# Hybrid recurrent and windowed-attention layer with gated MLP and decode tokens

A Trainium2 kernel in Tile, and a series of changes to it. Each change is traced through the code, then its result is given.

The kernel runs one hybrid layer over 2,048 prompt tokens and 8 decode tokens, cut into the four column blocks of `SUBS`. For each block it projects the normalised input, runs a gated linear recurrence in `rec_chunk` and windowed attention in `attn_item` (with `decode` for the 8 extra tokens), and writes the mixed result to the DRAM tile `hs`; a second stage then runs the gated MLP in two groups. The matrix products of `mm3` split each operand into a high and a low `F32R` part and accumulate three matmuls in PSUM, while the scalar, vector and GpSimd engines do the elementwise work. All tiles come from tagged pools, Tile adds the waits for tile accesses and slot turns, and `at(t)` only sets scheduling priorities. `ap1` has one buffer per tag, and most of the `decode` tiles borrow tags of `rec_chunk` such as `xc`, `xch`, `xcl`, `ra`, `ia` and `gt`.

## The inputs

The reference program's inputs, by name, type and shape:

~~~text
x_prompt: float32 [1, 2048, 1024]
x_sample: float32 [8, 1, 1024]
cache_k_win: float32 [1, 8, 128, 2, 64]
cache_v_win: float32 [1, 8, 128, 2, 64]
state_conv: float32 [1, 8, 3, 512]
state_h: float32 [1, 8, 512]
norm1_g: float32 [1, 1024]
w_in: float32 [1, 1024, 1792]
conv_w: float32 [1, 4, 512]
conv_b: float32 [1, 512]
gate_a_w: float32 [1, 8, 64, 64]
gate_a_b: float32 [1, 512]
gate_x_w: float32 [1, 8, 64, 64]
gate_x_b: float32 [1, 512]
lru_lambda: float32 [1, 512]
attn_sinks: float32 [1, 8]
rec_norm_g: float32 [1, 512]
attn_norm_g: float32 [1, 512]
w_out: float32 [1, 1024, 1024]
norm2_g: float32 [1, 1024]
w_gate: float32 [1, 1024, 2816]
w_up: float32 [1, 1024, 2816]
w_down: float32 [1, 2816, 1024]
final_norm_g: float32 [1024]
~~~

## The kernel

This version passes the check below.

~~~python
from contextlib import ExitStack, contextmanager
import concourse.bass as bass
from concourse import mybir
F32 = mybir.dt.float32
F32R = mybir.dt.float32r
AF = mybir.ActivationFunctionType
ALU = mybir.AluOpType
AX = mybir.AxisListType
P = 128
D = 1024
KD = D // P
SEQ = 2048
NB = 8
NTOK = SEQ + NB
DREC = 512
CR = DREC // P
DFF = 2816
NF = DFF // P
HD = 64
G = 4
EPS = 1e-6
NEG = -3.0e38
SCALE = 0.125
GELU_C = 0.7978845608028654
SUBS = [(0, 520, [(0, 260), (260, 260)], 104, 5)] + [
    (520 + 512 * i, 512, [(0, 512)], 128, 4) for i in range(3)
]
GROUPS = [[0, 1], [2, 3]]
TM = 520
TG = 1032
U_IP, U_OP, U_F = 6.2, 5.4, 10.5
T_IP = [10.0, 98.0, 230.0, 362.0]
T_OP = [186.0, 318.0, 450.0, 500.0]
T_B = [545.0, 545.0 + 22 * 3 * U_F + 20]
ORDER = [0, 4, 1, 5, 2, 6, 3, 7, 8, 9, 10, 11, 12, 13]
V_G1, V_RG, V_AG, V_G2, V_GF = 0, 8, 12, 16, 24
V_CW, V_CB, V_AB, V_XB, V_LAM, V_SK, V_SKC = 32, 48, 52, 56, 60, 64, 72
NV = 73
def hybrid_step(tc, xT, vecs, cst, gatew, win, wout, wgate, wup, wdown, kT, vC, ck, cv, sconv, sh0,
                yT, pkT, pvT, pconv, phs, skw, svw, sconv_o, sh_o):
    nc = tc.nc
    with ExitStack() as ctx:
        E = ctx.enter_context
        cp = E(tc.tile_pool(name="cp", bufs=1))
        rwp = E(tc.tile_pool(name="rwp", bufs=3))
        wp = E(tc.tile_pool(name="wp", bufs=4))
        xsp = E(tc.tile_pool(name="xsp", bufs=2))
        accp = E(tc.tile_pool(name="accp", bufs=2))
        sqp = E(tc.tile_pool(name="sqp", bufs=2))
        bcp = E(tc.tile_pool(name="bcp", bufs=3))
        bigp = E(tc.tile_pool(name="bigp", bufs=16))
        dp = E(tc.tile_pool(name="dp", bufs=1, space=bass.MemoryType.DRAM))
        ps_acc = E(tc.tile_pool(name="ps_acc", bufs=3, space=bass.MemoryType.PSUM))
        ps_s = E(tc.tile_pool(name="ps_s", bufs=2, space=bass.MemoryType.PSUM))
        ps_t = E(tc.tile_pool(name="ps_t", bufs=1, space=bass.MemoryType.PSUM))
        ps_o = E(tc.tile_pool(name="ps_o", bufs=1, space=bass.MemoryType.PSUM))
        ps_m = E(tc.tile_pool(name="ps_m", bufs=1, space=bass.MemoryType.PSUM))
        def acc_tile(name):
            return ps_acc.tile([P, 512], F32, tag="acc", name=name)
        def s_tile(name):
            return ps_s.tile([P, 512], F32, tag="s", name=name)
        def t_tile(name):
            return ps_t.tile([P, 512], F32, tag="t", name=name)
        def o_tile(name):
            return ps_o.tile([P, 512], F32, tag="o", name=name)
        def m_tile(name):
            return ps_m.tile([P, 512], F32, tag="m", name=name)
        vec = cp.tile([P, NV], F32, name="vec")
        nc.scalar.dma_start(vec, vecs)
        cs = cp.tile([P, 384], F32, name="cs")
        nc.scalar.dma_start(cs, cst)
        ident = cs[:, 0:P]
        mask = cs[:, P:P + 256]
        ones = cp.tile([P, P], F32, name="ones")
        nc.vector.memset(ones, 1.0)
        avg = cp.tile([P, 2], F32, name="avg")
        nc.vector.memset(avg[:, 0:1], 1.0 / D)
        nc.vector.memset(avg[:, 1:2], 1.0 / DREC)
        nhalf = cp.tile([P, 8], F32, name="nhalf")
        nc.vector.memset(nhalf, -0.5)
        rs2 = cp.tile([P, 4, 5], F32, name="rs2")
        hs = dp.tile([P, KD, NTOK], F32, name="hs")
        nc.gpsimd.dma_start(skw[:, 0:127, :], ck)
        nc.gpsimd.dma_start(svw[:, 0:127, :], cv)
        nc.gpsimd.dma_start(sconv_o[:, :, 0:2, :], sconv[:, :, 1:3, :])
        def col(i):
            return vec[:, i:i + 1]
        @contextmanager
        def at(t):
            p = tc.cur_priority
            tc.cur_priority = int(t * 100)
            yield
            tc.cur_priority = p
        def split_weights(src, name, t, dst=None):
            ws = []
            for i in range(2):
                c = slice(i * 512, i * 512 + 512)
                raw = rwp.tile([P, 512], F32, tag="raw", name=f"raw_{name}_{i}")
                with at(t - 15):
                    nc.sync.dma_start(raw, src[:, c])
                w = dst[:, i] if dst is not None else wp.tile([P, 2, 512], F32R, tag="whl", name=f"w_{name}_{i}")
                with at(t - 8 + i * 2.5):
                    nc.vector.tensor_copy(w[:, 0, :], raw)
                    nc.gpsimd.tensor_tensor(w[:, 1, :], raw, w[:, 0, :].bitcast(F32), op=ALU.subtract)
                ws.append(w)
            return ws
        def mm3(out, ws, k, xh, xl, first, last):
            w, m0 = ws[k // 4], k % 4 * P
            wh, wl = w[:, 0, m0:m0 + P], w[:, 1, m0:m0 + P]
            nc.tensor.matmul(out, wh, xh, start=first, stop=False)
            nc.tensor.matmul(out, wh, xl, start=False, stop=False)
            nc.tensor.matmul(out, wl, xh, start=False, stop=last)
        def rstd_cols(acc, w, nt, which, out, name):
            ps = m_tile(f"st_{name}")
            for j in range(nt):
                nc.tensor.matmul(ps[:w, j:j + 1], acc[:, j * w:(j + 1) * w], avg[:, which:which + 1],
                                 start=True, stop=True)
            nc.vector.tensor_scalar(out, ps[:w, :nt], EPS, None, ALU.add)
            nc.gpsimd.tensor_tensor(out, out, nhalf[:w, :nt], op=ALU.pow)
        def row_bcast(cols, w, nt, diag, out, name):
            dv = diag[:w, :nt * w].rearrange("p (j i) -> p j i", j=nt)
            nc.gpsimd.tensor_tensor(
                dv,
                ident[:w, :w].unsqueeze(1).to_broadcast([w, nt, w]),
                cols.unsqueeze(2).to_broadcast([w, nt, w]),
                op=ALU.mult,
            )
            per = 512 // w
            for j0 in range(0, nt, per):
                jn = min(per, nt - j0)
                ps = m_tile(f"bc_{name}_{j0}")
                for j in range(jn):
                    nc.tensor.matmul(ps[:, j * w:(j + 1) * w], ones[:w, :], diag[:w, (j0 + j) * w:(j0 + j + 1) * w],
                                     start=True, stop=True)
                nc.scalar.copy(out[:, j0 * w:(j0 + jn) * w], ps[:, :jn * w])
        def stat_acc(pool_a, pool_s, src, T, name, t, n):
            acc = pool_a.tile([P, TM], F32, tag="acc", name=f"acc_{name}")
            for k in range(n):
                v = src(k)
                with at(t(k)):
                    if k == 0:
                        nc.scalar.square(acc[:, :T], v)
                    else:
                        sq = pool_s.tile([P, TM], F32, tag="sq", name=f"sq_{name}_{k}")
                        nc.scalar.square(sq[:, :T], v)
                        nc.gpsimd.tensor_tensor(acc[:, :T], acc[:, :T], sq[:, :T], op=ALU.add)
            return acc
        def hn_prep(s, t0, dt):
            c0, T, _, w, nt = SUBS[s]
            with at(t0 - 3):
                diag = sqp.tile([P, TM], F32, tag="sq", name=f"hd{s}")
                bc = bcp.tile([P, TM], F32, tag="bc", name=f"hbc{s}")
                row_bcast(rs2[:w, s, :nt], w, nt, diag, bc, f"h{s}")
            hn = []
            for k in range(KD):
                stg = xsp.tile([P, TM], F32, tag="xs", name=f"stg{s}_{k}")
                ht = bigp.tile([P, 2, TM], F32R, tag="big", name=f"hn{s}_{k}")
                with at(t0 + dt * k - 6):
                    nc.sync.dma_start(stg[:, :T], hs[:, k, c0:c0 + T])
                with at(t0 + dt * k):
                    nc.scalar.activation(ht[:, 0, :T], stg[:, :T], AF.Copy, scale=col(V_G2 + k))
                    nc.vector.scalar_tensor_tensor(ht[:, 1, :T], stg[:, :T], col(V_G2 + k),
                                                   ht[:, 0, :T].bitcast(F32), ALU.mult, ALU.subtract)
                hn.append(ht)
            state[s] = dict(hn=hn, bc=bc)
        state = {}
        with ExitStack() as actx:
            A = actx.enter_context
            ap1 = A(tc.tile_pool(name="ap1", bufs=1))
            ap2 = A(tc.tile_pool(name="ap2", bufs=2))
            gw = ap1.tile([P, 2, 2, 512], F32R, name="gw")
            hist = ap1.tile([P, CR, 3], F32, name="hist")
            nc.vector.memset(hist, 0.0)
            carry = ap1.tile([P, CR], F32, name="carry")
            nc.vector.memset(carry, 0.0)
            scv = ap1.tile([P, CR, 3, NB], F32, name="scv")
            nc.scalar.dma_start(scv, sconv)
            sh = ap1.tile([P, CR, NB], F32, name="sh")
            nc.scalar.dma_start(sh, sh0)
            KK = ap1.tile([P, 2, 640], F32R, name="KK")
            KL = ap1.tile([P, 640], F32R, name="KL")
            qraw = ap1.tile([P, G, TM], F32, name="qraw")
            rrec = ap1.tile([P, CR, TM], F32, name="rrec")
            ratt = ap1.tile([P, CR, TM], F32, name="ratt")
            sp = ap1.tile([P, 8, CR], F32, name="sp")
            c2 = ap1.tile([P, CR], F32, name="c2")
            nc2 = ap1.tile([P, CR], F32, name="nc2")
            hab = ap1.tile([P, CR], F32, name="hab")
            hxb = ap1.tile([P, CR], F32, name="hxb")
            nsk = ap1.tile([P, 9], F32, name="nsk")
            lam = vec[:, V_LAM:V_LAM + CR]
            def prologue():
                v = nc.vector
                v.tensor_scalar(hab, vec[:, V_AB:V_AB + CR], 0.5, None, ALU.mult)
                v.tensor_scalar(hxb, vec[:, V_XB:V_XB + CR], 0.5, None, ALU.mult)
                v.tensor_scalar(nsk, vec[:, V_SK:V_SK + 9], -1.0, None, ALU.mult)
                e, s, s2, t, u = sp[:, 0], sp[:, 1], sp[:, 2], sp[:, 3], sp[:, 4]
                v.tensor_scalar(u, lam, -1.0, None, ALU.mult)
                v.tensor_tensor(t, u, lam, ALU.min)
                nc.scalar.activation(e, t, AF.Exp)
                v.tensor_scalar(s, e, 2.0, None, ALU.add)
                v.reciprocal(s, s)
                v.tensor_tensor(s, s, e, ALU.mult)
                v.tensor_tensor(s2, s, s, ALU.mult)
                v.tensor_scalar(t, s2, 1.0 / 19.0, 1.0 / 17.0, ALU.mult, ALU.add)
                for n in (15, 13, 11, 9, 7, 5, 3, 1):
                    v.tensor_tensor(t, t, s2, ALU.mult)
                    v.tensor_scalar(t, t, 1.0 / n, None, ALU.add)
                v.tensor_tensor(t, t, s, ALU.mult)
                v.tensor_scalar(u, u, 0.0, None, ALU.max)
                v.scalar_tensor_tensor(t, t, 2.0, u, ALU.mult, ALU.add)
                v.tensor_scalar(c2, t, 4.0, None, ALU.mult)
                v.tensor_scalar(nc2, t, -4.0, None, ALU.mult)
            def prep(s):
                c0, T, nbl, w, nt = SUBS[s]
                t0 = 1.0 if s == 0 else T_IP[s] - 34
                dt = 1.0 if s == 0 else 3.0
                xn, xss = [], []
                for k in range(KD):
                    xs = xsp.tile([P, TM], F32, tag="xs", name=f"xs{s}_{k}")
                    with at(t0 + dt * k - 6):
                        nc.sync.dma_start(xs[:, :T], xT[:, k, c0:c0 + T])
                    xt = bigp.tile([P, 2, TM], F32R, tag="big", name=f"xn{s}_{k}")
                    with at(t0 + dt * k):
                        nc.scalar.activation(xt[:, 0, :T], xs[:, :T], AF.Copy, scale=col(V_G1 + k))
                        nc.vector.scalar_tensor_tensor(xt[:, 1, :T], xs[:, :T], col(V_G1 + k),
                                                       xt[:, 0, :T].bitcast(F32), ALU.mult, ALU.subtract)
                    xn.append(xt)
                    xss.append(xs)
                    if k == 0:
                        acc = accp.tile([P, TM], F32, tag="acc", name=f"xacc{s}")
                    with at(t0 + dt * k + 0.5):
                        if k == 0:
                            nc.scalar.square(acc[:, :T], xs[:, :T])
                        else:
                            sq = sqp.tile([P, TM], F32, tag="sq", name=f"xsq{s}_{k}")
                            nc.scalar.square(sq[:, :T], xs[:, :T])
                            nc.gpsimd.tensor_tensor(acc[:, :T], acc[:, :T], sq[:, :T], op=ALU.add)
                with at(t0 + dt * KD):
                    cols = ap1.tile([P, 5], F32, tag="xcols", name=f"xcols{s}")
                    rstd_cols(acc[:, :T], w, nt, 0, cols[:w, :nt], f"x{s}")
                    diag = sqp.tile([P, TM], F32, tag="sq", name=f"xdiag{s}")
                    bc = bcp.tile([P, TM], F32, tag="bc", name=f"xbc{s}")
                    row_bcast(cols[:w, :nt], w, nt, diag, bc, f"x{s}")
                state[s] = dict(xn=xn, bc=bc)
            def evict(s, u, dst):
                _, T, nbl, _, _ = SUBS[s]
                t = T_IP[s] + U_IP * ORDER.index(u)
                w = split_weights(win[u], f"in{s}_{u}", t)
                xn, bc = state[s]["xn"], state[s]["bc"]
                for i, (n0, nn) in enumerate(nbl):
                    ps = acc_tile(f"ip{s}_{u}_{i}")
                    with at(t + i * U_IP / 2):
                        for k in range(KD):
                            mm3(ps[:, :nn], w, k, xn[k][:, 0, n0:n0 + nn], xn[k][:, 1, n0:n0 + nn],
                                k == 0, k == KD - 1)
                    with at(t - 4):
                        nc.vector.tensor_tensor(dst[:, n0:n0 + nn], ps[:, :nn], bc[:, n0:n0 + nn], ALU.mult)
                return t + U_IP
            def rt(tag, name):
                return ap1.tile([P, TM], F32, tag=tag, name=name)
            def rec_chunk(s, c):
                _, T, nbl, _, _ = SUBS[s]
                xr = ap2.tile([P, TM + 3], F32, tag="xr", name=f"xr{s}_{c}")
                with at(T_IP[s]):
                    nc.gpsimd.tensor_copy(xr[:, 0:3], hist[:, c, :])
                t = evict(s, c, xr[:, 3:])
                with at(t):
                    nc.gpsimd.tensor_copy(hist[:, c, :], xr[:, 512:515])
                    cw = [col(V_CW + c * 4 + j) for j in range(4)]
                    xc = rt("xc", f"xc{s}_{c}")
                    nc.scalar.activation(xc[:, :512], xr[:, 0:512], AF.Identity, bias=col(V_CB + c), scale=cw[0])
                    if T > 512:
                        nc.scalar.activation(xc[:, 512:T], scv[:, c, 0, :], AF.Identity, bias=col(V_CB + c),
                                             scale=cw[0])
                    for j in (1, 2, 3):
                        n = T if j == 3 else 512
                        nc.vector.scalar_tensor_tensor(xc[:, :n], xr[:, j:j + n], cw[j], xc[:, :n],
                                                       ALU.mult, ALU.add)
                        if T > 512 and j < 3:
                            nc.vector.scalar_tensor_tensor(xc[:, 512:T], scv[:, c, j, :], cw[j], xc[:, 512:T],
                                                           ALU.mult, ALU.add)
                    if T > 512:
                        nc.scalar.dma_start(sconv_o[:, c, 2, :], xr[:, 515:515 + NB])
                    xch = ap1.tile([P, TM], F32R, tag="xch", name=f"xch{s}_{c}")
                    xcl = ap1.tile([P, TM], F32R, tag="xcl", name=f"xcl{s}_{c}")
                    nc.scalar.copy(xch[:, :T], xc[:, :T])
                    nc.vector.tensor_tensor(xcl[:, :T], xc[:, :T], xch[:, :T].bitcast(F32), ALU.subtract)
                ra = rt("ra", f"ra{s}_{c}")
                ia = rt("ia", f"ia{s}_{c}")
                with at(t + 6):
                    for gi, (dst, hb) in enumerate(((ra, hab), (ia, hxb))):
                        for n0, nn in nbl:
                            ps = m_tile(f"g{s}_{c}_{gi}_{n0}")
                            mm3(ps[:, :nn], [gw[:, 0], gw[:, 1]], gi * 4 + c, xch[:, n0:n0 + nn], xcl[:, n0:n0 + nn],
                                True, True)
                            nc.scalar.activation(dst[:, n0:n0 + nn], ps[:, :nn], AF.Tanh, bias=hb[:, c:c + 1],
                                                 scale=0.5)
                    ix = ap2.tile([P, TM], F32, tag="ix", name=f"ix{s}_{c}")
                    nc.vector.scalar_tensor_tensor(ix[:, :T], ia[:, :T], 1.0, xc[:, :T], ALU.add, ALU.mult)
                    a = ap2.tile([P, TM], F32, tag="a", name=f"a{s}_{c}")
                    q2 = ap2.tile([P, TM], F32, tag="q2", name=f"q2{s}_{c}")
                    nc.scalar.activation(a[:, :T], ra[:, :T], AF.Exp, bias=nc2[:, c:c + 1], scale=nc2[:, c:c + 1])
                    nc.scalar.activation(ra[:, :T], ra[:, :T], AF.Tanh, bias=c2[:, c:c + 1], scale=c2[:, c:c + 1])
                    nc.scalar.square(q2[:, :T], a[:, :T])
                    nc.vector.scalar_tensor_tensor(q2[:, :T], q2[:, :T], 1.0, ra[:, :T], ALU.add, ALU.mult)
                with at(T_IP[s] + U_IP * ORDER.index(c | 1) + 26):
                    nc.scalar.activation(q2[:, :T], q2[:, :T], AF.Sqrt)
                    nc.vector.scalar_tensor_tensor(ix[:, :T], q2[:, :T], 0.5, ix[:, :T], ALU.mult, ALU.mult)
                    h = q2
                    nc.vector.tensor_tensor_scan(h[:, :512], a[:, :512], ix[:, :512],
                                                 carry[:, c:c + 1], ALU.mult, ALU.add)
                    nc.gpsimd.tensor_copy(carry[:, c:c + 1], h[:, 511:512])
                    if T > 512:
                        nc.vector.tensor_tensor(h[:, 512:T], a[:, 512:T], sh[:, c, :], ALU.mult)
                        nc.vector.tensor_tensor(h[:, 512:T], h[:, 512:T], ix[:, 512:T], ALU.add)
                        nc.scalar.dma_start(sh_o[:, c, :], h[:, 512:T])
                gr = rrec[:, c, :]
                t = evict(s, 4 + c, gr)
                gt = rt("gt", f"gt{s}_{c}")
                with at(t + 4):
                    nc.scalar.square(gt[:, :T], gr[:, :T])
                    nc.vector.tensor_scalar(gt[:, :T], gt[:, :T], 0.044715, 1.0, ALU.mult, ALU.add)
                    nc.gpsimd.tensor_tensor(gt[:, :T], gt[:, :T], gr[:, :T], op=ALU.mult)
                    nc.scalar.activation(gt[:, :T], gt[:, :T], AF.Tanh, scale=GELU_C)
                    nc.vector.scalar_tensor_tensor(gr[:, :T], gt[:, :T], 1.0, gr[:, :T], ALU.add, ALU.mult)
                with at(T_IP[s] + U_IP * ORDER.index(c | 1) + 32):
                    nc.vector.scalar_tensor_tensor(gr[:, :T], gr[:, :T], 0.5, h[:, :T], ALU.mult, ALU.mult)
            def group_norm(s, raw, gcol, k0, name, t):
                _, T, _, w, nt = SUBS[s]
                acc = stat_acc(accp, sqp, lambda c: raw[:, c, :T], T, f"{name}{s}", lambda k: t, CR)
                with at(t):
                    cols = ap1.tile([P, 5], F32, tag=f"{name}cols", name=f"{name}cols{s}")
                    rstd_cols(acc[:, :T], w, nt, 1, cols[:w, :nt], f"{name}{s}")
                    diag = sqp.tile([P, TM], F32, tag="sq", name=f"{name}diag{s}")
                    bc = bcp.tile([P, TM], F32, tag="bc", name=f"{name}bc{s}")
                    row_bcast(cols[:w, :nt], w, nt, diag, bc, f"{name}{s}")
                    for c in range(CR):
                        g = col(gcol + c)
                        mt = bigp.tile([P, 2, TM], F32R, tag="big", name=f"mix{s}_{k0 + c}")
                        nc.vector.tensor_tensor(raw[:, c, :T], raw[:, c, :T], bc[:, :T], ALU.mult)
                        nc.scalar.activation(mt[:, 0, :T], raw[:, c, :T], AF.Copy, scale=g)
                        nc.vector.scalar_tensor_tensor(mt[:, 1, :T], raw[:, c, :T], g, mt[:, 0, :T].bitcast(F32),
                                                       ALU.mult, ALU.subtract)
                        state[s].setdefault("mix", {})[k0 + c] = mt
            def k_unit(s):
                kr = ap1.tile([P, TM], F32, tag="kraw", name=f"kraw{s}")
                if s > 0:
                    with at(T_IP[s] + U_IP * ORDER.index(8) - 4):
                        nc.vector.tensor_copy(KK[:, :, 0:P], KK[:, :, 512:640].bitcast(F32))
                        nc.vector.tensor_copy(KL[:, 0:P], KL[:, 512:640].bitcast(F32))
                t = evict(s, 8, kr)
                m = slice(P, P + 512)
                with at(t):
                    nc.scalar.copy(KK[0:64, 0, m], kr[0:64, :512])
                    nc.scalar.copy(KK[64:128, 1, m], kr[64:128, :512])
                    nc.vector.tensor_copy(KK[64:128, 0, m], kr[0:64, :512])
                    nc.vector.tensor_copy(KK[0:64, 1, m], kr[64:128, :512])
                    nc.vector.tensor_tensor(KL[0:64, m], kr[0:64, :512], KK[0:64, 0, m].bitcast(F32), ALU.subtract)
                    nc.vector.tensor_tensor(KL[64:128, m], kr[64:128, :512], KK[64:128, 1, m].bitcast(F32),
                                            ALU.subtract)
                    if s == 3:
                        nc.scalar.dma_start(pkT, kr[:, 384:512])
                state[s]["kr"] = kr
            vts = {}
            def v_unit(s):
                vr = ap1.tile([P, TM], F32, tag="vraw", name=f"vraw{s}")
                t = evict(s, 9, vr)
                with at(t):
                    for b in range(4):
                        ps = m_tile(f"vt{s}_{b}")
                        nc.tensor.transpose(ps[:, 0:P], vr[:, b * P:(b + 1) * P], ident)
                        vt = ap1.tile([P, 4, HD], F32R, tag=f"vt{(s * 4 + b) % 6}", name=f"vt{s}_{b}")
                        pv = ps[:, 0:P].rearrange("p (a d) -> p a d", a=2)
                        hi = vt[:, 0:4:3, :]
                        nc.scalar.copy(hi, pv)
                        nc.vector.tensor_tensor(vt[:, 1:3, :], pv, hi.bitcast(F32), ALU.subtract)
                        vts[s * 4 + b] = vt
                    if s == 3:
                        nc.scalar.dma_start(pvT, vr[:, 384:512])
                state[s]["vr"] = vr
            def attn_item(s, b, kv, t):
                gb = s * 4 + b
                kbs = [1] if gb == 0 else [0, 1]
                k0 = kbs[0] * P
                kn = len(kbs) * P
                qs = slice(b * P, (b + 1) * P)
                hr = slice(64 * kv, 64 * kv + 64)
                lr = slice(64 - 64 * kv, 128 - 64 * kv)
                with at(t):
                    qst = ap2.tile([P, G, P], F32R, tag="qst", name=f"qst{gb}_{kv}")
                    nc.scalar.copy(qst[hr], qraw[hr, :, qs])
                    nc.vector.tensor_tensor(qst[lr], qraw[hr, :, qs], qst[hr].bitcast(F32), ALU.subtract)
                sc = ap2.tile([P, G, 256], F32, tag="sc", name=f"sc{gb}_{kv}")
                mx = ap2.tile([P, 5, G], F32, tag="mx", name=f"mx{gb}_{kv}")
                with at(t + 2):
                    for g2 in range(2):
                        ps = s_tile(f"s{gb}_{kv}_{g2}")
                        for gi in range(2):
                            g = g2 * 2 + gi
                            o = ps[:, gi * 256:gi * 256 + kn]
                            ks = slice(b * P + k0, b * P + k0 + kn)
                            nc.tensor.matmul(o, qst[:, g, :], KK[:, kv, ks], start=True, stop=False)
                            nc.tensor.matmul(o, qst[hr, g, :], KL[hr, ks], start=False, stop=True)
                        for gi in range(2):
                            g = g2 * 2 + gi
                            nc.vector.tensor_tensor_reduce(
                                sc[:, g, :kn], ps[:, gi * 256:gi * 256 + kn], mask[:, k0:k0 + kn], 1.0, NEG,
                                ALU.add, ALU.max, accum_out=mx[:, 0, g:g + 1])
                    ns = nsk[:, kv * G:kv * G + G]
                    nc.vector.scalar_tensor_tensor(mx[:, 1, :], mx[:, 0, :], -SCALE, ns, ALU.mult, ALU.min)
                with at(t + 4):
                    for g in range(G):
                        nc.scalar.activation(sc[:, g, :kn], sc[:, g, :kn], AF.Exp, bias=mx[:, 1, g:g + 1],
                                             scale=SCALE, accum_out=mx[:, 2, g:g + 1])
                    nc.vector.tensor_tensor(mx[:, 3, :], mx[:, 1, :], ns, ALU.subtract)
                    nc.scalar.activation(mx[:, 4, :], mx[:, 3, :], AF.Exp)
                    nc.vector.tensor_tensor(mx[:, 2, :], mx[:, 2, :], mx[:, 4, :], ALU.add)
                    nc.vector.reciprocal(mx[:, 2, :], mx[:, 2, :])
                    for g in range(G):
                        nc.vector.tensor_scalar(sc[:, g, :kn], sc[:, g, :kn], mx[:, 2, g:g + 1], None, ALU.mult)
                pts = []
                with at(t + 8):
                    for i, kb in enumerate(kbs):
                        pt = t_tile(f"pt{gb}_{kv}_{kb}")
                        for g in range(G):
                            nc.tensor.transpose(pt[:, g * P:(g + 1) * P], sc[:, g, i * P:(i + 1) * P], ident)
                        ph = ap2.tile([P, 512], F32R, tag="pth", name=f"pth{gb}_{kv}_{kb}")
                        pl = ap2.tile([P, 512], F32R, tag="ptl", name=f"ptl{gb}_{kv}_{kb}")
                        nc.scalar.copy(ph, pt)
                        nc.vector.tensor_tensor(pl, pt, ph.bitcast(F32), ALU.subtract)
                        pts.append((kb, ph, pl))
                with at(t + 10):
                    po = o_tile(f"o{gb}_{kv}")
                    for i, (kb, ph, pl) in enumerate(pts):
                        vt = vts[gb - 1 + kb][:, 2 * kv:2 * kv + 2, :].rearrange("p a d -> p (a d)")
                        nc.tensor.matmul(po, vt, ph, start=i == 0, stop=False)
                        nc.tensor.matmul(po, vt, pl, start=False, stop=i == len(pts) - 1)
                    pov = po.rearrange("p (g q) -> p g q", g=G)
                    ov = ratt[hr, :, qs]
                    nc.scalar.copy(ov, pov[lr])
                    nc.vector.tensor_tensor(ov, pov[hr], ov, ALU.add)
            def decode(t):
                kr, vr = state[0]["kr"], state[0]["vr"]
                with at(t):
                    kc = ap2.tile([P, NB * P], F32, tag="sc", name="kc")
                    nc.sync.dma_start(kc, kT)
                    vc = ap2.tile([P, NB * P], F32, tag="sc", name="vc")
                    nc.sync.dma_start(vc, vC)
                    qd = ap1.tile([P, NB, 2, G], F32, tag="ra", name="qd")
                    nc.gpsimd.memset(qd, 0.0)
                    for kv in range(2):
                        hr = slice(64 * kv, 64 * kv + 64)
                        nc.vector.tensor_copy(qd[hr, :, kv, :], qraw[hr, :, 512:520].rearrange("p g b -> p b g"))
                    qf = qd.rearrange("p b v g -> p (b v g)")
                    ps = m_tile("dS")
                    for b in range(NB):
                        nc.tensor.matmul(ps[:, b * 8:b * 8 + 8], kc[:, b * P:(b + 1) * P], qf[:, b * 8:b * 8 + 8],
                                         start=True, stop=True)
                    st = ap1.tile([P, 64], F32, tag="ia", name="dst")
                    nc.scalar.copy(st, ps[:, 0:64])
                    pr = ap1.tile([P, NB, 8], F32, tag="xcl", name="dpr")
                    nc.vector.tensor_tensor(pr, qf.rearrange("p (b g) -> p b g", b=NB),
                                            kr[:, 512:520].unsqueeze(2).to_broadcast([P, NB, 8]), ALU.mult)
                    ps2 = m_tile("dS2")
                    nc.tensor.transpose(ps2[0:64, 0:P], st, ident)
                    nc.tensor.matmul(ps2[0:64, P:P + 1], pr.rearrange("p b g -> p (b g)"), ones[:, 0:1],
                                     start=True, stop=True)
                    sd = ap1.tile([64, 136], F32, tag="gt", name="dsd")
                    nc.scalar.copy(sd[:, 0:129], ps2[0:64, 0:129])
                    dm = ap1.tile([64, 8], F32, name="dm")
                    ns = nsk[0:64, 8:9]
                    nc.vector.tensor_reduce(dm[:, 0:1], sd[:, 0:129], axis=AX.X, op=ALU.max)
                    nc.vector.scalar_tensor_tensor(dm[:, 1:2], dm[:, 0:1], -SCALE, ns, ALU.mult, ALU.min)
                    nc.scalar.activation(sd[:, 0:129], sd[:, 0:129], AF.Exp, bias=dm[:, 1:2], scale=SCALE,
                                         accum_out=dm[:, 2:3])
                    nc.vector.tensor_tensor(dm[:, 3:4], dm[:, 1:2], ns, ALU.subtract)
                    nc.scalar.activation(dm[:, 4:5], dm[:, 3:4], AF.Exp)
                    nc.vector.tensor_tensor(dm[:, 2:3], dm[:, 2:3], dm[:, 4:5], ALU.add)
                    nc.vector.reciprocal(dm[:, 2:3], dm[:, 2:3])
                    nc.vector.tensor_scalar(sd[:, 0:129], sd[:, 0:129], dm[:, 2:3], None, ALU.mult)
                    dg = ap1.tile([64, 64], F32, tag="xc", name="ddg")
                    nc.vector.tensor_scalar(dg, ident[0:64, 0:64], sd[:, 128:129], None, ALU.mult)
                    ps3 = m_tile("dS3")
                    nc.tensor.transpose(ps3[:, 0:64], sd[:, 0:P], ident[0:64, 0:64])
                    nc.tensor.matmul(ps3[:, 64:128], ones[0:64, :], dg, start=True, stop=True)
                    pt = ap1.tile([P, P], F32, tag="xch", name="dpt")
                    nc.scalar.copy(pt, ps3[:, 0:P])
                    ps4 = m_tile("dS4")
                    for b in range(NB):
                        nc.tensor.matmul(ps4[:, b * 8:b * 8 + 8], vc[:, b * P:(b + 1) * P], pt[:, b * 8:b * 8 + 8],
                                         start=True, stop=True)
                    od = ap1.tile([P, NB, 8], F32, tag="ia", name="dod")
                    nc.vector.tensor_tensor(od, pt[:, 64:128].rearrange("p (b g) -> p b g", b=NB),
                                            vr[:, 512:520].unsqueeze(2).to_broadcast([P, NB, 8]), ALU.mult)
                    nc.vector.tensor_tensor(od, od, ps4[:, 0:64].rearrange("p (b g) -> p b g", b=NB), ALU.add)
                    for kv in range(2):
                        hr = slice(64 * kv, 64 * kv + 64)
                        nc.vector.tensor_copy(ratt[hr, :, 512:520],
                                              od[hr, :, kv * G:kv * G + G].rearrange("p b g -> p g b"))
                    ps5 = m_tile("dS5")
                    nc.tensor.transpose(ps5[0:NB, 0:P], kr[:, 512:520], ident)
                    nc.tensor.transpose(ps5[0:NB, P:2 * P], vr[:, 512:520], ident)
                    kn = ap1.tile([NB, 2 * P], F32, tag="xcl", name="dkn")
                    nc.scalar.copy(kn, ps5[0:NB, 0:2 * P])
                    nc.scalar.dma_start(skw[:, 127, :], kn[:, 0:P])
                    nc.scalar.dma_start(svw[:, 127, :], kn[:, P:2 * P])
            def out_proj(s):
                c0, T, nbl, w, nt = SUBS[s]
                mix = state[s]["mix"]
                acc = accp.tile([P, TM], F32, tag="acc", name=f"hacc{s}")
                for m in range(KD):
                    t = T_OP[s] + U_OP * m
                    wt = split_weights(wout[m], f"out{s}_{m}", t)
                    xs = xsp.tile([P, TM], F32, tag="xs", name=f"xr{s}_{m}")
                    with at(t - 6):
                        nc.sync.dma_start(xs[:, :T], xT[:, m, c0:c0 + T])
                    for n0, nn in nbl:
                        ps = acc_tile(f"op{s}_{m}_{n0}")
                        with at(t + n0 * 0.01):
                            for k in range(KD):
                                mm3(ps[:, :nn], wt, k, mix[k][:, 0, n0:n0 + nn], mix[k][:, 1, n0:n0 + nn],
                                    k == 0, k == KD - 1)
                        with at(t - 4):
                            nc.vector.tensor_tensor(xs[:, n0:n0 + nn], xs[:, n0:n0 + nn], ps[:, :nn], ALU.add)
                    with at(t + 6):
                        nc.sync.dma_start(hs[:, m, c0:c0 + T], xs[:, :T])
                        if m == 0:
                            nc.scalar.square(acc[:, :T], xs[:, :T])
                        else:
                            sq = sqp.tile([P, TM], F32, tag="sq", name=f"hsq{s}_{m}")
                            nc.scalar.square(sq[:, :T], xs[:, :T])
                            nc.gpsimd.tensor_tensor(acc[:, :T], acc[:, :T], sq[:, :T], op=ALU.add)
                with at(T_OP[s] + 8 * U_OP + 10):
                    rstd_cols(acc[:, :T], w, nt, 0, rs2[:w, s, :nt], f"h{s}")
            prep(0)
            split_weights(gatew, "gate", 20, dst=gw)
            with at(12):
                prologue()
            for s in range(4):
                for c in range(CR):
                    rec_chunk(s, c)
                k_unit(s)
                v_unit(s)
                for c in range(G):
                    evict(s, 10 + c, qraw[:, c, :])
                tq = T_IP[s] + 14 * U_IP
                if s == 0:
                    decode(tq + 12)
                for b in range(4):
                    for kv in range(2):
                        attn_item(s, b, kv, tq + (b * 2 + kv) * (5.0 if s == 3 else 8.5))
                if s + 1 < 4:
                    prep(s + 1)
                if s > 0:
                    out_proj(s - 1)
                group_norm(s, rrec, V_RG, 0, "rc", (T_IP[s + 1] + 4) if s < 3 else T_OP[2] + 30)
                group_norm(s, ratt, V_AG, 4, "at", T_OP[s] - 14)
            with at(T_OP[2]):
                nc.scalar.dma_start(pconv, hist)
                nc.scalar.dma_start(phs, carry)
            hn_prep(0, T_OP[2] + 20, 3.0)
            out_proj(3)
        with ExitStack() as bctx:
            B = bctx.enter_context
            bp2 = B(tc.tile_pool(name="bp2", bufs=2))
            yp = B(tc.tile_pool(name="yp", bufs=16))
            dn = [0]
            def down_tile(name):
                dn[0] += 1
                return (s_tile, o_tile, s_tile, t_tile)[dn[0] % 4](name)
            for gi, subs in enumerate(GROUPS):
                tb = T_B[gi]
                offs, nbl, o = {}, [], 0
                for s in subs:
                    offs[s] = o
                    nbl += [(s, n0, nn, o + n0) for n0, nn in SUBS[s][2]]
                    o += SUBS[s][1]
                    if s > 0:
                        hn_prep(s, tb - 16 + 8 * (s % 2), 1.0)
                ys = {}
                for s in subs:
                    c0, T = SUBS[s][:2]
                    for m in range(KD):
                        y = yp.tile([P, TM], F32, tag="y", name=f"y{s}_{m}")
                        with at(tb + 20 + m):
                            nc.sync.dma_start(y[:, :T], hs[:, m, c0:c0 + T])
                        ys[s, m] = y
                def gate_up(f):
                    t = tb + 3 * U_F * f
                    fh = bp2.tile([P, TG], F32R, tag="fh", name=f"fh{gi}_{f}")
                    fl = bp2.tile([P, TG], F32R, tag="fl", name=f"fl{gi}_{f}")
                    gs = bp2.tile([P, TG], F32, tag="gs", name=f"gs{gi}_{f}")
                    by_sub = f in (0, NF - 1)
                    wg = split_weights(wgate[f], f"g{gi}_{f}", t)
                    wu = split_weights(wup[f], f"u{gi}_{f}", t + (U_F / 2 if by_sub else U_F))
                    for j, (s, n0, nn, o) in enumerate(nbl):
                        hn, bc = state[s]["hn"], state[s]["bc"]
                        tj = t + 10.2 * o / TG * (2 if by_sub else 1)
                        ps = acc_tile(f"pg{gi}_{f}_{o}")
                        with at(tj):
                            for k in range(KD):
                                mm3(ps[:, :nn], wg, k, hn[k][:, 0, n0:n0 + nn], hn[k][:, 1, n0:n0 + nn],
                                    k == 0, k == KD - 1)
                        v = gs[:, o:o + nn]
                        with at(tj - 4):
                            nc.vector.tensor_tensor(v, ps[:, :nn], bc[:, n0:n0 + nn], ALU.mult)
                            nc.scalar.activation(v, v, AF.Silu)
                            nc.gpsimd.tensor_tensor(v, v, bc[:, n0:n0 + nn], op=ALU.mult)
                    for j, (s, n0, nn, o) in enumerate(nbl):
                        hn, bc = state[s]["hn"], state[s]["bc"]
                        tj = t + (10.2 * (o / TG * 2 + 0.5) if by_sub else 10.2 * (o / TG + 1))
                        ps = acc_tile(f"pu{gi}_{f}_{o}")
                        with at(tj):
                            for k in range(KD):
                                mm3(ps[:, :nn], wu, k, hn[k][:, 0, n0:n0 + nn], hn[k][:, 1, n0:n0 + nn],
                                    k == 0, k == KD - 1)
                        v = gs[:, o:o + nn]
                        with at(tj - 4):
                            nc.vector.tensor_tensor(v, ps[:, :nn], v, ALU.mult)
                            nc.scalar.copy(fh[:, o:o + nn], v)
                            nc.vector.tensor_tensor(fl[:, o:o + nn], v, fh[:, o:o + nn].bitcast(F32), ALU.subtract)
                    return fh, fl
                def down(f, ff):
                    t = tb + 3 * U_F * f + 5 * U_F if f < NF - 1 else tb + 3 * U_F * f + 3 * U_F
                    fh, fl = ff
                    wd = split_weights(wdown[f], f"d{gi}_{f}", t)
                    order = [(m, n) for n in nbl for m in range(KD)] if f == NF - 1 else \
                        [(m, n) for m in range(KD) for n in nbl]
                    for i, (m, (s, n0, nn, o)) in enumerate(order):
                        tj = t + 10.2 * i / len(order)
                        ps = down_tile(f"pd{gi}_{f}_{m}_{o}")
                        y = ys[s, m]
                        with at(tj):
                            mm3(ps[:, :nn], wd, m, fh[:, o:o + nn], fl[:, o:o + nn], True, True)
                        with at(tj - 4):
                            nc.vector.tensor_tensor(y[:, n0:n0 + nn], y[:, n0:n0 + nn], ps[:, :nn], ALU.add)
                prev = None
                for f in range(NF):
                    cur = (f, gate_up(f))
                    if prev is not None:
                        down(*prev)
                    prev = cur
                down(*prev)
                tf = tb + 3 * U_F * NF + U_F
                for s in subs:
                    c0, T, _, w, nt = SUBS[s]
                    acc = stat_acc(accp, sqp, lambda m: ys[s, m][:, :T], T, f"f{s}", lambda m: tf, KD)
                    with at(tf):
                        cols = bp2.tile([P, 5], F32, tag="fcols", name=f"fcols{s}")
                        rstd_cols(acc[:, :T], w, nt, 0, cols[:w, :nt], f"f{s}")
                        diag = sqp.tile([P, TM], F32, tag="sq", name=f"fd{s}")
                        bc = bcp.tile([P, TM], F32, tag="bc", name=f"fbc{s}")
                        row_bcast(cols[:w, :nt], w, nt, diag, bc, f"f{s}")
                        for m in range(KD):
                            v = ys[s, m][:, :T]
                            nc.vector.scalar_tensor_tensor(v, v, col(V_GF + m), bc[:, :T], ALU.mult, ALU.mult)
                            nc.sync.dma_start(yT[:, m, c0:c0 + T], v)
_INS = [
    ("xT", (P, KD, NTOK)), ("vecs", (P, NV)), ("cst", (P, 384)), ("gatew", (P, 1024)),
    ("win", (14, P, 1024)), ("wout", (8, P, 1024)), ("wgate", (NF, P, 1024)), ("wup", (NF, P, 1024)),
    ("wdown", (NF, P, 1024)), ("kT", (P, NB * P)), ("vC", (P, NB * P)), ("ck", (NB, 127, P)),
    ("cv", (NB, 127, P)), ("sconv", (P, CR, 3, NB)), ("sh0", (P, CR, NB)),
]
_OUTS = [
    ("yT", (P, KD, NTOK)), ("pkT", (P, P)), ("pvT", (P, P)), ("pconv", (P, CR, 3)), ("phs", (P, CR)),
    ("skw", (NB, P, P)), ("svw", (NB, P, P)), ("sconv_o", (P, CR, 3, NB)), ("sh_o", (P, CR, NB)),
]
TCK = {}
def build(nc, tile):
    args = [nc.dram_tensor(f"in_{n}", s, F32, kind="ExternalInput").ap() for n, s in _INS]
    args += [nc.dram_tensor(f"out_{n}", s, F32, kind="ExternalOutput").ap() for n, s in _OUTS]
    with tile.TileContext(nc, **TCK) as tc:
        hybrid_step(tc, *args)
def layout_inputs(inputs):
    import numpy as np
    def chunks(v, n):
        return np.asarray(v).reshape(n, P).T
    def units(w):
        k, m = w.shape[0] // P, w.shape[1] // P
        return w.reshape(k, P, m, P).transpose(2, 1, 0, 3).reshape(m, P, k * P)
    i = {k: np.asarray(v) for k, v in inputs.items()}
    f32 = np.float32
    xp, xs = i["x_prompt"][0], i["x_sample"][:, 0]
    x = np.concatenate([xp[:512], xs, xp[512:]], axis=0)
    perm = np.concatenate([np.concatenate([np.arange(HD) + h * HD, np.arange(HD) + (4 + h) * HD]) for h in range(4)])
    w_in = i["w_in"][0]
    win = np.concatenate([w_in[:, :1024], w_in[:, 1536:1792], w_in[:, 1024:1536][:, perm]], axis=1)
    w_out = i["w_out"][0]
    wout = np.concatenate([w_out[:512], w_out[512:][perm]], axis=0)
    sinks = i["attn_sinks"][0]
    skc = np.zeros((P, 1), f32)
    skc[:64, 0] = np.tile(sinks, NB)
    vecs = np.concatenate([
        chunks(i["norm1_g"][0], 8), chunks(i["rec_norm_g"][0], 4), chunks(i["attn_norm_g"][0][perm], 4),
        chunks(i["norm2_g"][0], 8), chunks(i["final_norm_g"], 8),
        i["conv_w"][0].reshape(4, CR, P).transpose(2, 1, 0).reshape(P, 16),
        chunks(i["conv_b"][0], 4), chunks(i["gate_a_b"][0], 4), chunks(i["gate_x_b"][0], 4),
        chunks(i["lru_lambda"][0], 4), np.tile(sinks[None], (P, 1)), skc,
    ], axis=1)
    q = np.arange(P)[:, None]
    k = np.arange(P)[None]
    cst = np.concatenate([np.eye(P, dtype=f32), np.where(k >= q, 0.0, NEG), np.where(k <= q, 0.0, NEG)],
                         axis=1).astype(f32)
    gatew = np.zeros((P, 8, P), f32)
    for gi, n in enumerate(("gate_a_w", "gate_x_w")):
        for c in range(CR):
            for j in range(2):
                r = slice(j * HD, j * HD + HD)
                gatew[r, gi * 4 + c, r] = i[n][0, 2 * c + j]
    ckw, cvw = i["cache_k_win"][0].reshape(NB, P, P), i["cache_v_win"][0].reshape(NB, P, P)
    arr = dict(
        xT=x.T.reshape(KD, P, NTOK).transpose(1, 0, 2), vecs=vecs, cst=cst, gatew=gatew.reshape(P, 1024),
        win=units(win), wout=units(wout), wgate=units(i["w_gate"][0]), wup=units(i["w_up"][0]),
        wdown=i["w_down"][0].reshape(NF, P, D),
        kT=ckw.transpose(2, 0, 1).reshape(P, NB * P), vC=cvw.transpose(1, 0, 2).reshape(P, NB * P),
        ck=ckw[:, 1:], cv=cvw[:, 1:],
        sconv=i["state_conv"][0].reshape(NB, 3, CR, P).transpose(3, 2, 1, 0),
        sh0=i["state_h"][0].reshape(NB, CR, P).transpose(2, 1, 0),
    )
    return {f"in_{n}": np.ascontiguousarray(arr[n]) for n, _ in _INS}
def layout_outputs(r):
    import numpy as np
    y = r["out_yT"].transpose(2, 1, 0).reshape(NTOK, D)
    yp = np.concatenate([y[:512], y[520:]], axis=0)[None]
    ys = y[512:520][:, None]
    return tuple(np.ascontiguousarray(a) for a in (
        yp, ys,
        r["out_pkT"].T.reshape(1, 1, P, 2, HD), r["out_pvT"].T.reshape(1, 1, P, 2, HD),
        r["out_pconv"].transpose(2, 1, 0).reshape(1, 1, 3, DREC), r["out_phs"].T.reshape(1, 1, DREC),
        r["out_skw"].reshape(1, NB, P, 2, HD), r["out_svw"].reshape(1, NB, P, 2, HD),
        r["out_sconv_o"].transpose(3, 2, 1, 0).reshape(1, NB, 3, DREC),
        r["out_sh_o"].transpose(2, 1, 0).reshape(1, NB, DREC),
    ))
def kernel(**inputs):
    import concourse.bacc as bacc
    import concourse.tile as tile
    from concourse.bass_utils import run_bass_kernel_spmd
    nc = bacc.Bacc("TRN2", target_bir_lowering=False, num_devices=1)
    build(nc, tile)
    r = run_bass_kernel_spmd(nc, [layout_inputs(inputs)], core_ids=[0])
    return layout_outputs(r.results[0])
~~~

## The check

Each version is built for the chip and then run in the instruction-level simulator with its race detector on. The run must end, and the outputs must be finite and agree with the reference within bounds. A version can fail by a data race (a PSUM bank conflict among them), a semaphore race, a deadlock, NaN or inf, wrong values, a read of memory that it has not written, or a refusal by the build. The simulator fills memory that was never written with NaN and refuses most reads of bytes that still belong to an earlier tile. Tile gives a tile its slot at its first write; tiles of one tag take their slots in the order in which the code first writes them, while other ready work may be reordered; a deadlock over slots is found when the kernel is built.

## Change 1, to the kernel above

~~~diff
--- before.py
+++ after.py
@@ -490,7 +490,7 @@
                     for b in range(NB):
                         nc.tensor.matmul(ps4[:, b * 8:b * 8 + 8], vc[:, b * P:(b + 1) * P], pt[:, b * 8:b * 8 + 8],
                                          start=True, stop=True)
-                    od = ap1.tile([P, NB, 8], F32, tag="ia", name="dod")
+                    od = ap1.tile([P, NB, 8], F32, tag="xch", name="dod")
                     nc.vector.tensor_tensor(od, pt[:, 64:128].rearrange("p (b g) -> p b g", b=NB),
                                             vr[:, 512:520].unsqueeze(2).to_broadcast([P, NB, 8]), ALU.mult)
                     nc.vector.tensor_tensor(od, od, ps4[:, 0:64].rearrange("p (b g) -> p b g", b=NB), ALU.add)
~~~

The change moves the decode tile `od` from tag `ia` to tag `xch` of `ap1`, the one-buffer tag that `pt` also uses. Two things are to be checked: whether every read of `pt` can finish before the first write of `od` needs the `xch` slot, and whether the `xch` tile of the next `rec_chunk` takes the slot only after the last read of `od`.

`pt` takes the one `xch` slot of `ap1` (`bufs=1`) at `nc.scalar.copy(pt, ps3[:, 0:P])`. It is then read by the eight matmuls into `ps4` and by `nc.vector.tensor_tensor(od, pt[:, 64:128].rearrange("p (b g) -> p b g", b=NB),`. That multiply is also the first write of `od`, so it is the instruction at which `od` must receive an `xch` slot.

A slot is given up only after every access of its tile. The multiply cannot be placed until `od` has the slot, `od` has the slot only when `pt` gives it up, and `pt` gives it up only after the multiply. One slot and two tiles live in one instruction close the circle. The add that reads `ps4` stands behind it, so `ps4` keeps the only `m` slot and `ps5 = m_tile("dS5")` waits as well.

In the order of the code, the `xch` tile of `rec_chunk(1, 0)` comes after `od`. Its turn never arrives, so the second place adds no fault of its own. The build finds a deadlock.

Verdict: it deadlocks.

Result: the version deadlocked.

~~~text
DeadlockException: Deadlock detected!
Tile xs2_2_3248 (needed by I-3249, InstDMACopy from kernel.py::222) is waiting for a slot of tag 'xs' of pool 'xsp' (bufs=2); all of that tag's slots are held by xs2_0_3233, xs2_1_3240.
Tile xr1_2_2301 (needed by I-2302, InstTensorCopy from kernel.py::266) is waiting for a slot of tag 'xr' of pool 'ap2' (bufs=2); all of that tag's slots are held by xr1_0_2071, xr1_1_2186.
Tile ip1_5_0_2268 (needed by I-2269, InstMatmult from kernel.py::110) is waiting for a slot of tag 'acc' of pool 'ps_acc' (bufs=3); all of that tag's slots are held by ip1_0_0_2083, ip1_1_0_2198, ip1_4_0_2153.
Tile dS5_1454 (needed by I-1455, InstMatmult from kernel.py::502) is waiting for a slot of tag 'm' of pool 'ps_m' (bufs=1); all of that tag's slots are held by dS4_1440.
[cut]
~~~

## Change 2, to the kernel above

~~~diff
--- before.py
+++ after.py
@@ -459,7 +459,7 @@
                                          start=True, stop=True)
                     st = ap1.tile([P, 64], F32, tag="ia", name="dst")
                     nc.scalar.copy(st, ps[:, 0:64])
-                    pr = ap1.tile([P, NB, 8], F32, tag="xcl", name="dpr")
+                    pr = ap1.tile([P, NB, 8], F32, tag="d1", name="dpr")
                     nc.vector.tensor_tensor(pr, qf.rearrange("p (b g) -> p b g", b=NB),
                                             kr[:, 512:520].unsqueeze(2).to_broadcast([P, NB, 8]), ALU.mult)
                     ps2 = m_tile("dS2")
~~~

The change gives the decode tile `pr` a tag of its own, `d1`, in `ap1` instead of a turn in `xcl`. Two things are to be checked: whether SBUF holds the additional `d1` slot beside every pool open at the same time, and whether `kn`, now the only decode tile in `xcl`, takes that slot only after the last read of the preceding `rec_chunk` tile.

`pr` is `[P, NB, 8]` in `F32`, 256 bytes per partition. With each tag at its largest tile, rounded up to 32 bytes and multiplied by `bufs`, the SBUF pools from `cp` to `bigp` take 110,336 bytes. `ap1` takes 64,672 and with `d1` 64,928; `ap2` takes 2 × 18,688 = 37,376. The sum is 212,640. The Trainium skill, "SBUF — State Buffer", gives 224 KiB less 16 KiB of descriptor scratch, about 208 KiB (about 212,800 bytes), so the pools fit. `bp2` and `yp` open only after `actx` closes and need 58,112 bytes in place of the 102,304 of `ap1` and `ap2`.

The `xcl` tile before `kn` belongs to `rec_chunk(0, 3)`. Its readers are gate matmuls: two gates times two column pieces, four `mm3` calls that each read `xl` once. They stand before `decode` in the code and need nothing from it, so the slot comes free and `nc.scalar.copy(kn, ps5[0:NB, 0:2 * P])` takes it after them. The tile of `rec_chunk(1, 0)` then waits for the two DMAs that read `kn`.

Verdict: it passes the check.

Result: the version passed the check.

## Change 3, on top of change 2

~~~diff
--- before.py
+++ after.py
@@ -484,13 +484,13 @@
                     ps3 = m_tile("dS3")
                     nc.tensor.transpose(ps3[:, 0:64], sd[:, 0:P], ident[0:64, 0:64])
                     nc.tensor.matmul(ps3[:, 64:128], ones[0:64, :], dg, start=True, stop=True)
-                    pt = ap1.tile([P, P], F32, tag="xch", name="dpt")
+                    pt = ap1.tile([P, P], F32, tag="d2", name="dpt")
                     nc.scalar.copy(pt, ps3[:, 0:P])
                     ps4 = m_tile("dS4")
                     for b in range(NB):
                         nc.tensor.matmul(ps4[:, b * 8:b * 8 + 8], vc[:, b * P:(b + 1) * P], pt[:, b * 8:b * 8 + 8],
                                          start=True, stop=True)
-                    od = ap1.tile([P, NB, 8], F32, tag="ia", name="dod")
+                    od = ap1.tile([P, NB, 8], F32, tag="xch", name="dod")
                     nc.vector.tensor_tensor(od, pt[:, 64:128].rearrange("p (b g) -> p b g", b=NB),
                                             vr[:, 512:520].unsqueeze(2).to_broadcast([P, NB, 8]), ALU.mult)
                     nc.vector.tensor_tensor(od, od, ps4[:, 0:64].rearrange("p (b g) -> p b g", b=NB), ALU.add)
~~~

The change gives the decode tile `pt` its own tag `d2` in `ap1` and moves `od` from tag `ia` to tag `xch`. Two things are to be checked: whether the `xch` slot can be free at the first write of `od` while `pt` is still being read, and whether SBUF holds the `d2` slot beside `d1` and every pool open at the same time.

`pt` is now the only tile of `d2`, so the `xch` holder before `od` is the tile of `rec_chunk(0, 3)`. Its readers are the subtraction into `xcl` and eight gate matmuls, two in each of four `mm3` calls, and none of them needs `od`. The slot is free while `pt` is still read from `d2`. The tile of `rec_chunk(1, 0)` follows after the two copies of `od` into `ratt`. No circle forms here.

`pt` is `[P, P]` in `F32`, 512 bytes per partition. Moving `pt` and `od` frees nothing, because `xch` and `ia` stay 2,080 bytes wide for `[P, TM]` tiles. `ap1` grows from 64,928 bytes in the version it starts from to 65,440, with sizes rounded up to 32 bytes. The SBUF pools from `cp` to `bigp` take 110,336.

The Trainium skill, "SBUF — State Buffer", leaves 208 KiB, 212,992 bytes, beside the descriptor scratch. At most 37,216 remain for `ap2`, whose tags need 18,688 bytes twice, 37,376. That is at least 160 bytes too many, so the build refuses `ap2`.

Verdict: the build refuses it.

Result: the version was refused by the build.

~~~text
ValueError: Not enough space for pool "ap2" with 36.5 kb per partition, max_allocated=0 in MemoryType.SB. There was 36.1875 kb per partition left
  Pool allocated at kernel.py:170
  line 740, in kernel: build(nc, tile)
  line 674, in build: hybrid_step(tc, *args)
  line 42, in hybrid_step: with ExitStack() as ctx:
~~~
